# A change to a kernel

A Trainium2 kernel in raw Bass. Each change is traced through the code before it is run; then its result is given, and at the end why.

## The inputs

From the reference program:

~~~python
D_MODEL = 1024
BATCH = 1
SEQ = 512
DEPTH = 1
N_META = 16
BLOCK = 128
META_PAD = BLOCK - N_META
HEAD_DIM = 64
SB_HEADS = (D_MODEL // 2) // HEAD_DIM
RWKV_HEADS = (D_MODEL // 2) // HEAD_DIM
SB_WIDTH = SB_HEADS * HEAD_DIM
RWKV_WIDTH = RWKV_HEADS * HEAD_DIM
MIX_WIDTH = SB_WIDTH + RWKV_WIDTH
D_FF = 2816
W_LORA = 32
A_LORA = 32
G_LORA = 96
N_RWKV_COLS = 3 * RWKV_WIDTH + W_LORA + A_LORA + G_LORA
IN_COLS = 3 * SB_WIDTH + N_RWKV_COLS
RMS_EPS = 1e-6
LNX_EPS = 64e-5
GRID_W = 64
A_HEADS = 4
B_HEADS = 8
NA_ROWS_MAX = 8
NA_COLS = 16
C_HEADS = 8
C_KV_HEADS = 2
WINDOW = 128
T5_BUCKETS = 32
T5_MAX_DIST = 128
N_BRANCH = 3
BRANCH_W = 512
A_COLS = 3 * A_HEADS * 2 * HEAD_DIM
B_COLS = 3 * B_HEADS * HEAD_DIM
C_COLS = (C_HEADS + 2 * C_KV_HEADS) * HEAD_DIM
IN_COLS_2 = A_COLS + B_COLS + C_COLS
EPS = 1e-6
NEG = -1e30
_drawn_inputs = setup_inputs
def setup_inputs(seed=0):
    out = dict(first_inputs(seed))
    for name, value in second_inputs(seed + 1).items():
        if name != "x":
            out[name + "_2"] = value
    return out
def setup_inputs(seed=0):
    import zlib
    import numpy as np
    out = dict(_drawn_inputs(seed))
    spreads = {}
    factors = {'ffn1_norm': 4.651,
     'mix_norm': 2.909,
     'rwkv_w_up': 3.522,
     'rwkv_k_k': 20.167,
     'rwkv_k_a': 2.77,
     'rwkv_lnx_w': 21.291,
     'rwkv_lnx_b': 21.362,
     'ffn2_norm': 6.824,
     'lambda_q2_2': 4.614,
     'lambda_k2_2': 175.288,
     'subln_gain_2': 2.885,
     'sink_logits_2': 66.333,
     'norm_ffn2_2': 3.049}
    for name, (base, spread) in spreads.items():
        noise = np.random.default_rng([zlib.crc32(name.encode()), seed]).standard_normal(out[name].shape)
        drawn = base * np.exp(spread * noise) if base else spread * noise
        out[name] = __import__('jax').numpy.asarray(drawn.astype(out[name].dtype))
    for name, factor in factors.items():
        out[name] = (out[name] * factor).astype(out[name].dtype)
    return out
~~~

## The kernel

This version passes the check below. Parts that the changes do not touch are left out, as marked.

~~~python
import itertools
import math
from contextlib import ExitStack
import numpy as np
import concourse.bass as bass
from concourse import mybir
F32 = mybir.dt.float32
F32R = mybir.dt.float32r
ALU = mybir.AluOpType
ACT = mybir.ActivationFunctionType
AX = mybir.AxisListType
D = 1024
DT = D // 128
NM, SEQ = 16, 512
L = NM + SEQ
# ... lines 16 to 18 left out
HD = 64
# ... lines 20 to 23 left out
CH = 64
# ... lines 25 to 42 left out
LP = FRONT + L
VECS = {}
def _vec_columns():
    at = 0
# ... lines 47 to 105 left out
    steps = [("p", 0, 1), ("p", 0, 5), ("p", 0, 2), ("root", 0, 0), ("p", 0, 6)]
# ... lines 107 to 113 left out
    last = FT - 1
# ... lines 115 to 127 left out
    last = downs(2)
# ... lines 129 to 143 left out
        self.done, ring, steps = {}, [], 0
# ... lines 145 to 157 left out
        self.items, self.at, self.half, self.freed = [], {}, [], []
        pairs, last = [], 0
# ... lines 160 to 185 left out
        self.loads, self.slot, self.loaded, self.wait, self.width = [], {}, {}, {}, {}
        free = {x: (0, None) for x in range(NR)}
# ... lines 188 to 250 left out
        self.engine, self.sems, self.passed = engine, sems, {}
    def wait_ge(self, name, value):
        if value > self.passed.get(name, 0):
            self.passed[name] = value
            self.engine.wait_ge(self.sems[name], value + GOES_ON.get(name, ("", 0))[1])
def taken_in_turn(takes, slots):
    at = {}
    for i, (name, _) in enumerate(takes):
        at[name] = (i % slots, takes[i - slots][1] if i >= slots else ("load", 0))
    return at
def pairs_in_turn(takes, released, first=0):
    at = {}
    for i, (name, end) in enumerate(takes):
        pair = (first + i) % 4
        at[name] = (pair, (released[2 * pair], released[2 * pair + 1]))
# ... lines 266 to 341 left out
def build(nc, dram, out):
    ctx = ExitStack()
    with ctx:
        S = {name: ctx.enter_context(nc.semaphore("s_" + name)) for name in SEMAPHORES}
# ... lines 346 to 357 left out
        X, at = place("X", 0, DT, L)
        WR, at = place("WR", at, NR, SLOT)
        WH, at = place("WH", at, NSPLIT, SLOT, dtype=F32R)
        WL, at = place("WL", at, NSPLIT, SLOT, dtype=F32R)
        CST, at = place("CST", at, NCONST)
        VEC, at = place("VEC", at, NVEC)
        RT, at = place("RT", at, L)
        TMP, at = place("TMP", at, 4, L)
        SM, at = place("SM", at, 64)
        ENDS, at = place("ENDS", at, 4, 1 + SEQ // CH)
# ... lines 368 to 370 left out
        NHI, at = place("NHI", at, DT, L, dtype=F32R)
        NLO, at = place("NLO", at, DT, L, dtype=F32R)
        FREE = at
        ACC_2, _ = place("ACC_2", total_cols // 8 * 8 - 2 * L, L)
        ACC, _ = place("ACC", (total_cols - L) // 8 * 8, L)
        OPH, at = place("OPH", AT_N, 6, 4, HALF, dtype=F32R)
        OPL, at = place("OPL", at, 6, 4, HALF, dtype=F32R)
        HH_A, at = place("HH_A", at, HS // 2, L, dtype=F32R)
        FILLER, _ = place("FILLER", at, 512)
        HL_A, at = place("HL_A", at, HS // 2, L, dtype=F32R)
        T4H, at = place("T4H", at, 4, HALF, dtype=F32R)
        WH_LAST, at = place("WH_LAST", at, 512, dtype=F32R)
        WL_LAST, at = place("WL_LAST", at, 512, dtype=F32R)
        assert at <= FREE + 16 * L + 5 * SEQ
        HH_B, at = place("HH_B", FREE + 16 * L + 5 * SEQ, HS // 2, L, dtype=F32R)
        HL_B, at = place("HL_B", at, HS // 2, L, dtype=F32R)
        TMPU, at = place("TMPU", at, 2, L)
        META, at = place("META", at, 2, DT, NM)
        FOLD, at = place("FOLD", at, 24)
        T14, at = place("T14", FREE + 22 * L + 10 * SEQ, 4, HALF)
        G12, at = place("G12", at, 2, HALF)
        T2F, at = place("T2F", at, 4, HALF)
        T3F, at = place("T3F", at, 4, HALF)
        WR_MORE, _ = place("WR_MORE", at - 8 * HALF, NX, SLOT)
        SUMS, at = place("SUMS", at, 4, 512)
        T4L, at = place("T4L", at, 4, HALF, dtype=F32R)
        NEGS, at = place("NEGS", at, 4, 8)
        assert at <= total_cols // 8 * 8 - 2 * L
        PS = ctx.enter_context(nc.psum_tensor("PS", [128, 8, 512], F32))
        bias_rows = nc.dram_tensor("bias_rows", [2, 12, NREL], F32).ap()
        KEEP = FREE + DT * L
        Y_S, at = place("Y_S", FREE - 192, 4, L)
        AT_KAPPA = at
        assert AT_KAPPA + 4 * LP == KEEP
        QK, at = place("QK", KEEP, 8, L)
        V, AT_RKV = place("V", at, 5, 512)
        GAP = AT_RKV - AT_KAPPA
        CHANNELS, _ = place("CHANNELS", AT_KAPPA, 2 * GAP)
        BOTH = CHANNELS.rearrange("p (w n) -> p w n", w=2)
        AREA = CHANNELS[:, GAP:GAP + 12 * LP].rearrange("p (a n) -> p a n", a=12)
        KAPPA = CHANNELS[:, 0:4 * LP].rearrange("p (a n) -> p a n", a=4)
        RHO, BETA, VV = AREA[:, 0:4, :], AREA[:, 4:8, :], AREA[:, 8:12, :]
        WA, at = place("WA", AT_RKV + 12 * LP, L)
        XG, AFTER_XG = place("XG", at, L)
        RAW, at_t = place("RAW", AFTER_XG, 2, L + 1)
        AFTER, _ = place("AFTER", AFTER_XG, 1792)
        BONUS, AFTER_BONUS = place("BONUS", AFTER_XG, 4, L)
        CHI, AT_END = place("CHI", AFTER_BONUS, 4, LP)
        KAPPA_T, BETA_T, RHO_T, CHI_T, VV_T = (t[:, :, FRONT:LP] for t in (KAPPA, BETA, RHO, CHI, VV))
        LORA, at = place("LORA", AT_END, 2, 512)
        KROOT, at = place("KROOT", at, HALF)
        assert at <= total_cols
        T_EVEN, at = place("T_EVEN", FREE, 3, L)
        assert at <= AT_KAPPA
        T_LAST, at = place("T_LAST", at_t, L)
        assert at <= AFTER_BONUS
        WORK = [(T_EVEN[:, 0, :], T_EVEN[:, 1, :], T_EVEN[:, 2, :]), (TMP[:, 2, :], TMP[:, 3, :], T_LAST)]
        KEEPS, at = place("KEEPS", AT_N, 4, 1344)
        PROD, at = place("PROD", at, 1344)
        assert at <= FREE - 192
        RENEW, at = place("RENEW", AT_END, 1344)
        assert at <= total_cols
        TURNED = [TMP.rearrange("p a n -> p (a n)")[:, 0:1792], AFTER]
        LORA_G, at = place("LORA_G", AT_END, 512)
        SMALL_1, at = place("SMALL_1", at, 768)
        assert at <= total_cols
        chunk_homes, chunk_turned = [], []
# ... lines 438 to 449 left out
        at = chunk_home(0, AT_N, None)
        at = chunk_home(1, at, SMALL_1)
        at = chunk_home(2, at, flat_tmp[:, 0:768])
        assert at <= FREE - 192
        at = chunk_home(3, KEEP, flat_tmp[:, 768:1536])
        RS, SA = (flat_tmp[:, 1536 + 256 * i:1792 + 256 * i].rearrange("p (a n) -> p a n", a=4) for i in range(2))
        ST, at = place("ST", at, 2, 4, HD)
        STT, at = place("STT", at, 4, HD)
        BCV4, at = place("BCV4", at, 3, 4, HD)
        chunk_turned.append(BCV4)
        Y_R, _ = place("Y_R", AT_RKV - 4 * L, 4, L)
        assert at <= AT_RKV - 4 * L
        CEN, at = place("CEN", AFTER_BONUS, 4, L)
        HROOT, at = place("HROOT", at, 128)
        assert at <= AT_END
        YHI, _ = place("YHI", KEEP, DT, L, dtype=F32R)
        YLO, _ = place("YLO", AT_RKV, DT, L, dtype=F32R)
        QK2, at = place("QK2", FREE, 22, L)
        VA, at = place("VA", at, 5, 512)
        VB, at = place("VB", at, 5, 512)
        VC, AFTER_V = place("VC", at, 5, 128)
        ROWS, at = place("ROWS", AFTER_V, 2, NREL)
        HOT, at = place("HOT", at, NREL)
        TAB, at = place("TAB", at, 12)
        WIN, at = place("WIN", at, NREL)
        YL, at = place("YL", AFTER_V, 8, SEQ, dtype=F32R)
        VT, _ = place("VT", AFTER_V + 8 * SEQ - 64, 4, L)
        OA, at = place("OA", at, 16, 128)
        VMB, at = place("VMB", at, 6, 128)
        STAT, at = place("STAT", at, 6, 5, 2)
        NSINK, at = place("NSINK", at, NH)
        NORMS, at = place("NORMS", at, 4, 16)
        SQUARED, at = place("SQUARED", at, 128)
        assert at <= total_cols
        flat = TMP.rearrange("p a n -> p (a n)")
        VBO = flat[:, 0:1536].rearrange("p (a n) -> p a n", a=3)
        VCT = TMP[:, 3, :]
        YH, at = place("YH", FREE, 12, SEQ, dtype=F32R)
        MH, at = place("MH", at, DT, SEQ, dtype=F32R)
        ML_FIRST, _ = place("ML_FIRST", at, 2, SEQ, dtype=F32R)
        YL_C, at = place("YL_C", FREE + 22 * L, 4, SEQ, dtype=F32R)
        ML_REST, at = place("ML_REST", at, DT - 2, SEQ, dtype=F32R)
        ML = [ML_FIRST[:, m, :] if m < 2 else ML_REST[:, m - 2, :] for m in range(DT)]
        assert at <= AFTER_V - 640
        P, at = place("P", AT_N, 6, L)
        PT, at = place("PT", at, 2, 896)
        HANK, at = place("HANK", at, 2, 912)
# ... lines 497 to 499 left out
        def cst(name, rows=128, cols=128):
            return CST[0:rows, CONSTS[name]:CONSTS[name] + cols]
# ... lines 502 to 981 left out
        def pe_square_sums(e, q, f, src, k, opens=False):
# ... lines 983 to 986 left out
            for t in ((4, 3) if f == 2 else (s,)):
# ... lines 988 to 994 left out
                for i, a, n in tiles_in(R):
                    last = e.matmul(at[:, i:i + 1], data[:, a:a + 128], cst("ones", 128, 1), start=opens, stop=k == DT - 1,
                                    skip_group_check=True)
# ... lines 998 to 1229 left out
        def dve_second_tile(e, q, f, n):
# ... lines 1231 to 1234 left out
            for x in range(2):
                src = PS[:, du_bank(n, 4), 0:wide(R)] if x == 0 else half_of(u if n % 2 else t, R, 1)
# ... lines 1237 to 1345 left out
        def pe_end(e, q):
            _, free = pair_of["down", 3, 2, DT - 1]
# ... lines 1348 to 1394 left out
        def pe_values(e, q, name, cols):
            per = SLOT // cols
            taken = [pair_of[name, x] for x in range(3)]
# ... lines 1398 to 1412 left out
        def act_values(e, q, name, cols, dst, s, done, between=None):
# ... lines 1414 to 1420 left out
            for t, (a, n) in enumerate(TOK):
                pair, _ = pair_of[name, t // 2]
# ... lines 1423 to 1429 left out
        def dve_grid_head(e, q, name, i, at, by):
            pair, _ = pair_of["head", "qk2", i]
# ... lines 1432 to 1566 left out
        def dve_shift(e, q, j, unit):
            name, i = unit
            if name == "in_wag":
                rows, mu, dst = ((64, vec("mu_wa", 0, 0, 64), WA[0:64, :]), (96, vec("mu_g", 0, 0, 96), XG[0:96, :]))[i]
            else:
                rows, mu, dst = 128, vec("mu", i), (RHO_T, CHI_T, VV_T)[i // 4][:, i % 4, :]
# ... lines 1573 to 1700 left out
        def pe_breaking(e, q):
            q.wait_ge("v_out", 5)
            for kind, p, x, y in sb_order:
# ... lines 1704 to 1728 left out
                if kind == "v":
# ... lines 1730 to 1736 left out
                    for n, t, at, o, w in pieces:
                        for half in range(2):
                            h = 2 * p + half
                            last = e.matmul(PS[HD * half:HD * half + HD, 7, o:o + w], V[0:n, t, h * HD:(h + 1) * HD],
                                            TURNED[half][0:n, at:at + w], start=t == 0, stop=t == 4,
                                            skip_group_check=True)
                    last.then_inc(S["sb_val"], 1)
        def act_breaking(e, q):
            for name, made in ("chi", 4), ("rho", 4), ("beta", 4), ("kappa", 8):
                q.wait_ge(name, made)
            for kind, p, x, y in sb_order:
# ... lines 1748 to 1755 left out
                if kind == "t":
# ... lines 1757 to 1761 left out
                    e.activation(TURNED[x][0:rows, at:at + w], PS[0:rows, 4 + n % 3, 0:w],
                                 ACT.Copy).then_inc(S["sb_pt"], 1)
        def dve_breaking(e, q):
# ... lines 1765 to 1767 left out
            def copied(p):
                q.wait_ge("sb_val", p + 1)
                e.tensor_copy(Y_S[:, p, NM:L], PS[:, 7, 0:SEQ]).then_inc(S["sb_copy"], 1)
            for h in range(NH):
# ... lines 1772 to 1774 left out
                e.tensor_tensor_scan(PROD[:, ::-1], KEEPS[:, h % 4, ::-1], RENEW[:, ::-1], 0.0, ALU.mult,
                                     ALU.add).then_inc(S["sb_scan"], 1)
# ... lines 1777 to 1783 left out
        def pool_breaking(e, q):
# ... lines 1785 to 1787 left out
            for k, at in enumerate((143, 415, 943, 1343)):
                q.wait_ge("sb_ends", k + 1)
                e.memset(RENEW[:, at:at + 1], 1.0).then_inc(S["sb_ends"], 1)
            q.wait_ge("sb_z", 24)
            e.memset(ST[:, 0], 0.0).then_inc(S["cleared"], 1)
# ... lines 1793 to 1832 stand in the diff
            return m.unsqueeze(1).broadcast_to([128, 4, CH * n])
        heads_in_turn = [(p, slice(HD * half, HD * half + HD), slice(HD - HD * half, 2 * HD - HD * half))
                         for p in range(4) for half in range(2)]
        def wide_of_pairs(t):
            return t.rearrange("p a w n -> p a (w n)")
        def pe_rwkv(e, q):
            q.wait_ge("beta", 4)
            q.wait_ge("kappa", 8)
            q.wait_ge("ends", 4)
            q.wait_ge("chi", 4)
# ... lines 1843 to 1877 stand in the diff
                                    last = e.matmul(PS[HD:128, bank, at:at + 64], src[HD:128, p, tok],
# ... lines 1879 to 1967 stand in the diff
            for c, k in mixed_order:
                NB, XC, TU, LT, PM, VH = chunk_homes[c % 4]
                BCV = chunk_turned[c % 5]
                if k == 1:
                    if c == 0:
                        for g in range(2):
                            q.wait_ge("turned", g + 1)
# ... lines 1975 to 1990 stand in the diff
                if 3 <= k < 13 and k % 2 == 1:
                    x = (k - 3) // 2
                    q.wait_ge("half", pm_at[c, x])
                    e.activation(PM, four(chunk_bank["half", c, x][0]), ACT.Copy).then_inc(S["pm"], 1)
                if k == 14:
                    q.wait_ge("solved", c + 1)
                    q.wait_ge("outs", c - 1)
                    e.activation(SA, four(chunk_bank["solve", c][0]), ACT.Copy, scale=-1.0).then_inc(S["sa"], 1)
# ... lines 1999 to 2016 stand in the diff
                    mask = CST[:, CHUNK["first_t"]:CHUNK["first_t"] + 2 * CH].rearrange("p (w n) -> p w n", w=2)
                    bank = chunk_bank["tus", c][0]
                    e.tensor_tensor(TU, PS[:, bank:bank + 2, 0:256].rearrange("p w (a n) -> p w a n", a=4),
                                    mask.unsqueeze(2).broadcast_to([128, 2, 4, CH]), ALU.mult).then_inc(S["t1"], 1)
                    q.wait_ge("t1", c + 1)
                    ident = CST[:, CHUNK["ident"]:CHUNK["ident"] + CH].unsqueeze(1).broadcast_to([128, 8, CH])
                    both = TU.rearrange("p w a n -> p (w a) n")
                    e.tensor_tensor(both, both, ident, ALU.add).then_inc(S["tu"], 1)
                if 3 <= k < 13 and k % 2 == 0:
                    x = (k - 4) // 2
                    bank = chunk_bank["corner", c, x][0]
                    q.wait_ge("corner", tu_at[c, x + 1] - sum(1 for (c2, y), n in tu_at.items()
                                                              if y == 0 and n < tu_at[c, x + 1]))
                    if x < 4:
                        both = TU.rearrange("p w a n -> p w (a n)")
                        e.tensor_tensor(both, both, PS[:, bank:bank + 2, 0:256], ALU.add).then_inc(S["tu"], 1)
                    else:
                        e.tensor_tensor(TU[:, 1], TU[:, 1], four(bank + 1), ALU.add).then_inc(S["tu"], 1)
# ... lines 2035 to 2041 stand in the diff
                if k == 13:
# ... lines 2043 to 2051 stand in the diff
                                    ALU.mult).then_inc(S["state"], 1)
        def pool_rwkv(e, q):
            q.wait_ge("rho", 4)
            for c, k in mixed_order:
                NB, XC, TU, LT, PM, VH = chunk_homes[c % 4]
                BCV = chunk_turned[c % 5]
                if 3 <= k < 13 and k % 2 == 1:
                    x = (k - 3) // 2
                    q.wait_ge("nb", c + 1)
                    q.wait_ge("half", pm_at[c, x - 1] if x else 0)
                    q.wait_ge("lt", pm_at[c, x] - 1)
                    e.tensor_tensor(LT, NB[:, :, 0], chunk_const(f"level_{LEVELS[x]}"), ALU.mult).then_inc(S["lt"], 1)
# ... lines 2064 to 2067 left out
        def pe_out_part(e, q, m, k, first):
# ... lines 2069 to 2072 left out
            hi, lo = YHI[:, k, NM:L], YLO[:, k, NM:L]
            o = PS[:, out_bank("w_out", m), :]
            e.matmul(o, wh, hi, start=first, stop=False, skip_group_check=True)
            e.matmul(o, wh, lo, start=False, stop=False, skip_group_check=True)
# ... lines 2077 to 2083 stand in the diff
            for c in range(4):
                q.wait_ge("csq", c + 1)
                for a in range(4):
                    last = e.matmul(PS[32 * a:32 * a + 32, SUM_BANK, 0:128], cst("head_of")[:, 32 * c:32 * c + 32],
# ... lines 2088 to 2093 left out
            for c in range(4):
                for a in range(4):
                    rows = slice(32 * a, 32 * a + 8)
                    last = e.matmul(PS[:, CEN_BANK[a], 128 * c:128 * c + 128], cst(f"of_head_{c}")[rows, :],
                                    HROOT[rows, :], start=c == 0, stop=True, skip_group_check=True)
# ... lines 2099 to 2101 left out
            for c in range(4):
# ... lines 2103 to 2107 left out
                        pe_out_part(e, q, 2, k, k == 0)
                if c >= 2:
                    q.wait_ge("fin", c - 1)
                e.matmul(PS[:, GATE_BANK[c], :], LORA_G[0:96, 128 * c:128 * c + 128], XG[0:96, NM:L], start=True,
# ... lines 2112 to 2118 stand in the diff
            for c in range(4):
                e.activation(CEN[:, c, NM:L], PS[:, CEN_BANK[c], :], ACT.Copy, scale=vec("lnx_w", c)).then_inc(S["mean"], 1)
            q.wait_ge("m2", 1)
            e.activation(HROOT, PS[:, SUM_BANK, 0:128], ACT.Sqrt, bias=EPSV[:, 1:2], scale=1.0 / HD).then_inc(S["sdev"], 1)
            for c in range(4):
                q.wait_ge("fin", c + 1)
                e.activation(YHI[:, 4 + c, NM:L], Y_R[:, c, NM:L], ACT.Copy).then_inc(S["y_hi"], 1)
# ... lines 2126 to 2132 stand in the diff
                e.tensor_tensor(YLO[:, k, NM:L], Y_S[:, k, NM:L], YHI[:, k, NM:L].bitcast(F32),
                                ALU.subtract).then_inc(S["y_lo"], 1)
            q.wait_ge("sdev", 1)
            e.reciprocal(HROOT, HROOT).then_inc(S["srec"], 1)
# ... lines 2137 to 2140 left out
            def finish(c):
                q.wait_ge("nt1", c + 1)
                q.wait_ge("bonus", c + 1)
                e.scalar_tensor_tensor(out=CEN[:, c, NM:L], in0=CEN[:, c, NM:L], scalar=vec("lnx_b", c),
                                       in1=BONUS[:, c, NM:L], op0=ALU.add, op1=ALU.add).then_inc(S["nt2"], 1)
                q.wait_ge("nt2", c + 1)
                q.wait_ge("gated", c + 1)
                e.tensor_tensor(Y_R[:, c, NM:L], CEN[:, c, NM:L], PS[:, GATE_BANK[c], :], ALU.mult).then_inc(S["fin"], 1)
            def rest(c):
                q.wait_ge("y_hi", 4 + c + 1)
                e.tensor_tensor(YLO[:, 4 + c, NM:L], Y_R[:, c, NM:L], YHI[:, 4 + c, NM:L].bitcast(F32),
# ... lines 2152 to 2232 left out
        def act_project_2(e, q):
            for i, name in enumerate(heads_2):
# ... lines 2235 to 2242 left out
                if i == 20:
                    for t, cols in enumerate(grid_tiles):
                        n = cols.stop - cols.start
                        dst = VB[0:n, t, :] if t < 5 else VBO[:, t - 5, :]
# ... lines 2247 to 2250 left out
                if i == C_LAST:
                    pair, _ = pair_of["c_t",]
# ... lines 2253 to 2580 left out
        def sync_strip(e, q, kind, h):
# ... lines 2582 to 2589 left out
            for row, head, first, dims, at, n in pieces:
                src = bass.AP(tensor=bias_rows.tensor, offset=(row * 12 + head) * NREL + first, ap=[[1, 128]] + dims)
                dst = HANK[:, s % 2, at:at + n]
                if len(dims) == 2:
                    dst = dst.rearrange("p (a b) -> p a b", b=dims[1][1])
# ... lines 2595 to 2899 left out
~~~

## The check

Each version is built for the chip and then run in the instruction-level simulator with its race detector on. The run must end, and the outputs must be finite and agree with the reference within bounds. A version can fail by a data race, a semaphore race, a deadlock, NaN or inf, wrong values, a read of memory that it has not written, or a refusal by the build. The simulator fills memory that was never written with NaN and refuses most reads of bytes that still belong to an earlier tile.

## Change 1, to the kernel above

~~~diff
--- before.py
+++ after.py
@@ -1793,40 +1793,48 @@
             q.wait_ge("sb_scan", 8)
             e.dma_start(LORA_G[0:96, :], dram["g_up"]).then_inc(S["gate_up"], 16)
         mixed_order = [(c, r - 4 * c) for r in range(4 * 8 + 16) for c in range(9) if 0 <= r - 4 * c < 16]
+        TURNED_AT = {1: 2, 2: 0, 3: 1}
         def turned_out(c, g):
-            return "bcv", 2 + 6 * c + (2 * g + 2 if c < 8 else g + 1)
+            at = (1, 2, 0)[g]
+            return "bcv", 2 + 6 * c + (2 * at + 2 if c < 8 else at + 1)
+        GROWTH_BANK = 3
         chunk_takes, two_takes, tu_at = [], [], {}
         pm_at, tus = {}, 0
-        for c, k in mixed_order:
-            if k == 0:
-                chunk_takes += [(("nb", c), ("nb", c + 1)), (("xc", c), ("xc", c + 1))]
-            if k == 1:
-                tus += 1
-                tu_at[c, 0] = tus
-                two_takes.append((("tus", c), ("t1", c + 1)))
-                if c == 0:
-                    chunk_takes += [(("first", g), ("bcv", g + 1)) for g in range(2)]
-                chunk_takes += [(("tr", c, g), turned_out(c, g)) for g in range(3)]
-            if k == 2:
-                chunk_takes.append((("xv", c), ("vh", c + 1)))
-            if 3 <= k < 13 and k % 2 == 1:
-                pm_at[c, (k - 3) // 2] = len(pm_at) + 1
-                chunk_takes.append((("half", c, (k - 3) // 2), ("pm", len(pm_at))))
-            if 3 <= k < 13 and k % 2 == 0:
-                tus += 1
-                tu_at[c, (k - 2) // 2] = tus
-                two_takes.append((("corner", c, (k - 4) // 2), ("tu", tus)))
-            if k == 12 and 2 <= c < 6:
-                chunk_takes.append((("bs", c - 2), ("bonus", c - 1)))
-            if k == 13:
-                chunk_takes.append((("ks", c), ("rs", c + 1)))
-            if k == 14:
-                chunk_takes.append((("solve", c), ("sa", c + 1)))
-            if k == 15:
-                chunk_takes += [(("update", c), ("grown", c + 1))]
-                if c > 0:
-                    chunk_takes += [(("outs", c), ("yb", c))]
-        chunk_bank = taken_in_turn(chunk_takes, 4)
+        for r in range(4 * 8 + 16):
+            steps = {k: (r - k) // 4 for k in range(r % 4, 16, 4) if 0 <= r - k < 36}
+            for k in sorted(steps, reverse=True):
+                c = steps[k]
+                if k == 13:
+                    chunk_takes.append((("ks", c), ("rs", c + 1)))
+                if k == 14:
+                    chunk_takes.append((("solve", c), ("sa", c + 1)))
+                    if 2 in steps:
+                        chunk_takes.append((("xc", steps[2]), ("xc", steps[2] + 1)))
+                if 3 <= k < 13 and k % 2 == 1:
+                    pm_at[c, (k - 3) // 2] = len(pm_at) + 1
+                    chunk_takes.append((("half", c, (k - 3) // 2), ("pm", len(pm_at))))
+                if 3 <= k < 13 and k % 2 == 0:
+                    tus += 1
+                    tu_at[c, (k - 2) // 2] = tus
+                    two_takes.append((("corner", c, (k - 4) // 2), ("tu", tus)))
+                if k == 0:
+                    chunk_takes.append((("nb", c), ("nb", c + 1)))
+                if k == 0 and 4 in steps or k == 4 and 0 not in steps:
+                    chunk_takes.append((("xv", steps[4]), ("vh", steps[4] + 1)))
+                if k == 1:
+                    tus += 1
+                    tu_at[c, 0] = tus
+                    two_takes.append((("tus", c), ("t1", c + 1)))
+                    if c == 0:
+                        chunk_takes += [(("first", g), ("bcv", g + 1)) for g in range(2)]
+                if k == 2 and 14 not in steps:
+                    chunk_takes.append((("xc", c), ("xc", c + 1)))
+                if k in TURNED_AT:
+                    chunk_takes.append((("tr", c, TURNED_AT[k]), turned_out(c, TURNED_AT[k])))
+                if k == 3 and 2 <= steps.get(11, 0) < 6:
+                    c = steps[11]
+                    chunk_takes.append((("bs", c - 2), ("bonus", c - 1)))
+        chunk_bank = taken_in_turn(chunk_takes, 3)
         chunk_bank.update({name: (4 + 2 * i, free) for name, (i, free) in taken_in_turn(two_takes, 2).items()})
         def chunk_const(name, n=1):
             m = CST[:, CHUNK[name]:CHUNK[name] + CH * n]
@@ -1843,35 +1851,107 @@
             q.wait_ge("rho", 4)
             q.wait_ge("cleared", 4)
             q.wait_ge("sb_keep", 24)
-            for c, k in mixed_order:
-                NB, XC, TU, LT, PM, VH = chunk_homes[c % 4]
+            def tokens_of(c):
+                return slice(CH * c, CH * c + CH)
+            def taken(*name):
+                bank, free = chunk_bank[name]
+                q.wait_ge(*free)
+                return bank
+            def half_ready(c, x):
+                q.wait_ge("lt", pm_at[c, x])
+                q.wait_ge("tu", tu_at[c, x])
+                return taken("half", c, x)
+            def half_product(c, bank, p, f, u):
+                TU, LT = chunk_homes[c % 4][2:4]
+                return e.matmul(PS[u, bank, 64 * p:64 * p + 64], LT[f, p], TU[f, 0, p], start=p == 0, stop=True,
+                                skip_group_check=True)
+            def scores_product(c, bank, left, p, f):
+                return e.matmul(PS[f, bank, 128 * p:128 * p + 128].rearrange("p (w n) -> p w n", w=2),
+                                left[f, p, tokens_of(c)], BOTH[f, :, LP * p + CH * c:LP * p + CH * c + CH],
+                                start=p == 0, stop=True, skip_group_check=True)
+            def growth_product(c, x, p, f):
                 BCV = chunk_turned[c % 5]
-                tok = slice(CH * c, CH * c + CH)
-                S0 = ST[:, c % 2]
-                if k == 0:
-                    for name, left, sem in (("nb", BETA, "scored"), ("xc", CHI, "scored")):
-                        bank, free = chunk_bank[name, c]
-                        q.wait_ge(*free)
-                        for p, f, u in heads_in_turn:
-                            last = e.matmul(PS[f, bank, 128 * p:128 * p + 128].rearrange("p (w n) -> p w n", w=2),
-                                            left[f, p, tok], BOTH[f, :, LP * p + CH * c:LP * p + CH * c + CH],
-                                            start=p == 0, stop=True, skip_group_check=True)
-                        last.then_inc(S[sem], 1)
-                if k == 1:
-                    bank, free = chunk_bank["tus", c]
-                    q.wait_ge("sb_pt", 32)
-                    q.wait_ge("sb_copy", 4)
-                    q.wait_ge(*free)
-                    for w in range(2):
-                        for p, f, u in heads_in_turn:
-                            left, right, o = (KAPPA, BETA, f) if w == 0 else (BETA, KAPPA, u)
-                            last = e.matmul(PS[o, bank + w, 64 * p:64 * p + 64], left[f, p, tok], right[f, p, tok],
-                                            start=p == 0, stop=True, skip_group_check=True)
-                    last.then_inc(S["fscored"], 1)
+                left, right = ((BCV[f, 1, p], BCV[f, 2, p]), (BCV[f, 0, p], SA[f, p]))[x]
+                return e.matmul(PS[f, GROWTH_BANK, 64 * p:64 * p + 64], left, right, start=x == 0 and p == 0,
+                                stop=x == 1, skip_group_check=True)
+            def outs_product(c, x, p, f):
+                NB, XC = chunk_homes[c % 4][0:2]
+                left, right = ((ST[f, c % 2, p], RHO[f, p, tokens_of(c)]), (chunk_turned[c % 5][f, 2, p], XC[f, p, 1]),
+                               (SA[f, p], NB[f, p, 1]))[x]
+                return e.matmul(PS[f, GROWTH_BANK, 256 + 64 * p:320 + 64 * p], left, right,
+                                start=c == 8 and x == 0 and p == 0, stop=x == 2, skip_group_check=True)
+            def corner(c, x):
+                TU, _, PM = chunk_homes[c % 4][2:5]
+                q.wait_ge("pm", pm_at[c, x])
+                bank = taken("corner", c, x)
+                for p, f, u in heads_in_turn:
+                    if x < 4:
+                        e.matmul(PS[f, bank, 64 * p:64 * p + 64], TU[u, 1, p], PM[u, p], start=p == 0,
+                                 stop=True, skip_group_check=True)
+                    last = e.matmul(PS[u, bank + 1, 64 * p:64 * p + 64], PM[u, p], TU[u, 1, p], start=p == 0,
+                                    stop=True, skip_group_check=True)
+                last.then_inc(S["corner"], 1)
+            def turn(c, g):
+                bank = taken("tr", c, g)
+                width = 2 * CH if c < 8 else CH
+                for p in range(4):
+                    last = e.transpose(PS[0:width, bank, 128 * p:128 * p + 128],
+                                       (BETA, CHI, VV)[g][:, p, CH * c:CH * c + width], cst("ident"))
+                last.then_inc(S["turned"], 1)
+            def with_scores(steps):
+                if 12 in steps:
+                    corner(steps[12], 4)
+                if 8 in steps:
+                    corner(steps[8], 2)
+                if 4 in steps:
+                    corner(steps[4], 0)
+                new, old = steps.get(0), steps.get(4)
+                if new is not None:
+                    bank = taken("nb", new)
+                if old is not None:
+                    q.wait_ge("xc", old + 1)
+                    q.wait_ge(*turned_out(old, 2))
+                    values_bank = taken("xv", old)
+                for p, f, u in heads_in_turn:
+                    if new is not None:
+                        scored = scores_product(new, bank, BETA, p, f)
+                    if old is not None:
+                        seen = e.matmul(PS[u, values_bank, 64 * p:64 * p + 64], chunk_homes[old % 4][1][f, p, 0],
+                                        chunk_turned[old % 5][f, 2, p], start=p == 0, stop=True, skip_group_check=True)
+                if new is not None:
+                    scored.then_inc(S["scored"], 1)
+                if old is not None:
+                    seen.then_inc(S["xv"], 1)
+            def with_state(steps):
+                late = steps.get(13)
+                if late is not None:
+                    q.wait_ge("state", late)
+                    bank = taken("ks", late)
+                    q.wait_ge("grown", min(late, 1))
+                    q.wait_ge("yb", max(late - 1, 0))
+                    for p, f, u in heads_in_turn:
+                        kept = e.matmul(PS[u, bank, 64 * p:64 * p + 64], KAPPA[f, p, tokens_of(late)],
+                                        ST[f, late % 2, p], start=p == 0, stop=True, skip_group_check=True)
+                        if late < 8:
+                            growth_product(late, 0, p, f)
+                    kept.then_inc(S["ks"], 1)
+                for k, x in (9, 0), (5, 1):
+                    c = steps.get(k)
+                    if c is not None:
+                        bank = half_ready(c, (k - 3) // 2)
+                    for p, f, u in heads_in_turn:
+                        if c is not None:
+                            halved = half_product(c, bank, p, f, u)
+                        if late:
+                            outs_product(late, x, p, f)
+                    if c is not None:
+                        halved.then_inc(S["half"], 1)
+                c = steps.get(1)
+                if c is not None:
+                    tok = tokens_of(c)
                     if c == 0:
                         for g, parts in enumerate(((BETA, CHI), (VV,))):
-                            bank, free = chunk_bank["first", g]
-                            q.wait_ge(*free)
+                            bank = taken("first", g)
                             for w, src in enumerate(parts):
                                 for p in range(4):
                                     at = 256 * w + 64 * p
@@ -1879,89 +1959,84 @@
                                                     CST[HD:128, CHUNK["ident"]:CHUNK["ident"] + HD],
                                                     start=p == w == 0, stop=True, skip_group_check=True)
                             last.then_inc(S["turned"], 1)
-                    width = 2 * CH if c < 8 else CH
-                    for g, src in enumerate((BETA, CHI, VV)):
-                        bank, free = chunk_bank["tr", c, g]
-                        q.wait_ge(*free)
-                        for p in range(4):
-                            last = e.transpose(PS[0:width, bank, 128 * p:128 * p + 128],
-                                               src[:, p, CH * c:CH * c + width], cst("ident"))
-                        last.then_inc(S["turned"], 1)
-                if k == 2:
-                    bank, free = chunk_bank["xv", c]
-                    q.wait_ge("xc", c + 1)
-                    q.wait_ge(*turned_out(c, 2))
-                    q.wait_ge(*free)
+                    q.wait_ge("sb_pt", 32)
+                    q.wait_ge("sb_copy", 4)
+                    bank = taken("tus", c)
                     for p, f, u in heads_in_turn:
-                        last = e.matmul(PS[u, bank, 64 * p:64 * p + 64], XC[f, p, 0], BCV[f, 2, p], start=p == 0,
-                                        stop=True, skip_group_check=True)
-                    last.then_inc(S["xv"], 1)
-                if 3 <= k < 13 and k % 2 == 1:
-                    x = (k - 3) // 2
-                    bank, free = chunk_bank["half", c, x]
-                    q.wait_ge("lt", pm_at[c, x])
-                    q.wait_ge("tu", tu_at[c, x])
-                    q.wait_ge(*free)
+                        e.matmul(PS[f, bank, 64 * p:64 * p + 64], KAPPA[f, p, tok], BETA[f, p, tok],
+                                 start=p == 0, stop=True, skip_group_check=True)
+                        last = e.matmul(PS[u, bank + 1, 64 * p:64 * p + 64], BETA[f, p, tok], KAPPA[f, p, tok],
+                                        start=p == 0, stop=True, skip_group_check=True)
+                    last.then_inc(S["fscored"], 1)
+                    turn(c, 2)
+            def with_solve(steps):
+                late, new = steps.get(14), steps.get(2)
+                if late is not None:
+                    q.wait_ge("rs", late + 1)
+                    q.wait_ge("tu", tu_at[late, 5])
+                    solve_bank = taken("solve", late)
+                if new is not None:
+                    bank = taken("xc", new)
+                for p, f, u in heads_in_turn:
+                    if late is not None:
+                        solved = e.matmul(PS[f, solve_bank, 64 * p:64 * p + 64], chunk_homes[late % 4][2][u, 1, p],
+                                          RS[u, p], start=p == 0, stop=True, skip_group_check=True)
+                    if new is not None:
+                        scored = scores_product(new, bank, CHI, p, f)
+                if late is not None:
+                    solved.then_inc(S["solved"], 1)
+                if new is not None:
+                    scored.then_inc(S["scored"], 1)
+                if 10 in steps:
+                    corner(steps[10], 3)
+                if 6 in steps:
+                    corner(steps[6], 1)
+                if new is not None:
+                    turn(new, 0)
+            def with_growth(steps):
+                late = steps.get(15)
+                if late is not None:
+                    q.wait_ge("sa", late + 1)
+                c = steps.get(11)
+                if c is not None:
+                    bank = half_ready(c, 4)
+                for p, f, u in heads_in_turn:
+                    if c is not None:
+                        halved = half_product(c, bank, p, f, u)
+                    if late is not None and late < 8:
+                        grown = growth_product(late, 1, p, f)
+                if c is not None:
+                    halved.then_inc(S["half"], 1)
+                if late is not None and late < 8:
+                    grown.then_inc(S["updated"], 1)
+                c = steps.get(7)
+                if c is not None:
+                    bank = half_ready(c, 2)
+                for p, f, u in heads_in_turn:
+                    if c is not None:
+                        halved = half_product(c, bank, p, f, u)
+                    if late:
+                        seen = outs_product(late, 2, p, f)
+                if c is not None:
+                    halved.then_inc(S["half"], 1)
+                if late:
+                    seen.then_inc(S["outs"], 1)
+                c = steps.get(3)
+                if c is not None:
+                    bank = half_ready(c, 0)
                     for p, f, u in heads_in_turn:
-                        last = e.matmul(PS[u, bank, 64 * p:64 * p + 64], LT[f, p], TU[f, 0, p], start=p == 0,
-                                        stop=True, skip_group_check=True)
-                    last.then_inc(S["half"], 1)
-                if 3 <= k < 13 and k % 2 == 0:
-                    x = (k - 4) // 2
-                    bank, free = chunk_bank["corner", c, x]
-                    q.wait_ge("pm", pm_at[c, x])
-                    q.wait_ge(*free)
-                    for p, f, u in heads_in_turn:
-                        if x < 4:
-                            e.matmul(PS[f, bank, 64 * p:64 * p + 64], TU[u, 1, p], PM[u, p], start=p == 0,
-                                     stop=True, skip_group_check=True)
-                        last = e.matmul(PS[u, bank + 1, 64 * p:64 * p + 64], PM[u, p], TU[u, 1, p], start=p == 0,
-                                        stop=True, skip_group_check=True)
-                    last.then_inc(S["corner"], 1)
-                if k == 12 and 2 <= c < 6:
-                    bank, free = chunk_bank["bs", c - 2]
-                    q.wait_ge("rk", c - 1)
-                    q.wait_ge(*free)
-                    e.matmul(PS[:, bank, 0:SEQ], cst("pair_ones"), BONUS[:, c - 2, NM:L], start=True,
-                             stop=True).then_inc(S["rkb"], 1)
-                if k == 13:
-                    bank, free = chunk_bank["ks", c]
-                    q.wait_ge("state", c)
-                    q.wait_ge(*free)
-                    for p, f, u in heads_in_turn:
-                        last = e.matmul(PS[u, bank, 64 * p:64 * p + 64], KAPPA[f, p, tok], S0[f, p], start=p == 0,
-                                        stop=True, skip_group_check=True)
-                    last.then_inc(S["ks"], 1)
-                if k == 14:
-                    bank, free = chunk_bank["solve", c]
-                    q.wait_ge("rs", c + 1)
-                    q.wait_ge("tu", tu_at[c, 5])
-                    q.wait_ge(*free)
-                    for p, f, u in heads_in_turn:
-                        last = e.matmul(PS[f, bank, 64 * p:64 * p + 64], TU[u, 1, p], RS[u, p], start=p == 0,
-                                        stop=True, skip_group_check=True)
-                    last.then_inc(S["solved"], 1)
-                if k == 15:
-                    bank, free = chunk_bank["update", c]
-                    q.wait_ge(*free)
-                    for p, f, u in heads_in_turn:
-                        e.matmul(PS[f, bank, 64 * p:64 * p + 64], BCV[f, 1, p], BCV[f, 2, p], start=p == 0,
-                                 stop=False, skip_group_check=True)
-                    q.wait_ge("sa", c + 1)
-                    for p, f, u in heads_in_turn:
-                        last = e.matmul(PS[f, bank, 64 * p:64 * p + 64], BCV[f, 0, p], SA[f, p], start=False,
-                                        stop=True, skip_group_check=True)
-                    last.then_inc(S["updated"], 1)
-                    if c > 0:
-                        bank, free = chunk_bank["outs", c]
-                        q.wait_ge(*free)
-                        for w in range(3):
-                            for p, f, u in heads_in_turn:
-                                left, right = ((S0[f, p], RHO[f, p, tok]), (BCV[f, 2, p], XC[f, p, 1]),
-                                               (SA[f, p], NB[f, p, 1]))[w]
-                                last = e.matmul(PS[f, bank, 64 * p:64 * p + 64], left, right, start=p == w == 0,
-                                                stop=w == 2, skip_group_check=True)
-                        last.then_inc(S["outs"], 1)
+                        halved = half_product(c, bank, p, f, u)
+                    halved.then_inc(S["half"], 1)
+                    turn(c, 1)
+                    c = steps.get(11, 0)
+                    if 2 <= c < 6:
+                        bank = taken("bs", c - 2)
+                        q.wait_ge("rk", c - 1)
+                        e.matmul(PS[:, bank, 0:SEQ], cst("pair_ones"), BONUS[:, c - 2, NM:L], start=True,
+                                 stop=True).then_inc(S["rkb"], 1)
+            for r in range(4 * 8 + 16):
+                steps = {k: (r - k) // 4 for k in range(r % 4, 16, 4) if 0 <= r - k < 36}
+                (with_scores, with_state, with_solve, with_growth)[r % 4](steps)
         def four(bank, w=64):
             return PS[:, bank, 0:4 * w].rearrange("p (a n) -> p a n", a=4)
         def act_rwkv(e, q):
@@ -1975,16 +2050,17 @@
                             at = BCV[HD:128, 2 * g:2 * g + 2 - g].rearrange("p w a n -> p (w a n)")
                             e.activation(at, PS[HD:128, chunk_bank["first", g][0], 0:512 - 256 * g],
                                          ACT.Copy).then_inc(S["bcv"], 1)
-                    for g in range(3):
-                        turned = four(chunk_bank["tr", c, g][0], 128)
-                        q.wait_ge("turned", 2 + 3 * c + g + 1)
-                        q.wait_ge("updated", c - 3)
-                        q.wait_ge("outs", c - 4)
-                        e.activation(BCV[0:HD, g], turned[0:HD, :, 0:HD], ACT.Copy).then_inc(S["bcv"], 1)
-                        if c < 8:
-                            e.activation(chunk_turned[(c + 1) % 5][HD:128, g], turned[HD:128, :, HD:128],
-                                         ACT.Copy).then_inc(S["bcv"], 1)
-                if k == 2:
+                if k in TURNED_AT:
+                    g = TURNED_AT[k]
+                    turned = four(chunk_bank["tr", c, g][0], 128)
+                    q.wait_ge("turned", 2 + 3 * c + k)
+                    q.wait_ge("updated", c - 3)
+                    q.wait_ge("outs", c - 4)
+                    e.activation(BCV[0:HD, g], turned[0:HD, :, 0:HD], ACT.Copy).then_inc(S["bcv"], 1)
+                    if c < 8:
+                        e.activation(chunk_turned[(c + 1) % 5][HD:128, g], turned[HD:128, :, HD:128],
+                                     ACT.Copy).then_inc(S["bcv"], 1)
+                if k == 4:
                     q.wait_ge("xv", c + 1)
                     q.wait_ge("rs", c - 3)
                     e.activation(VH, four(chunk_bank["xv", c][0]), ACT.Copy).then_inc(S["vh"], 1)
@@ -1999,18 +2075,20 @@
                 if k == 15 and c > 0:
                     t0 = NM + CH * (c - 1)
                     q.wait_ge("outs", c)
-                    e.activation(Y_R[:, :, t0:t0 + CH], four(chunk_bank["outs", c][0]), ACT.Copy).then_inc(S["yb"], 1)
+                    q.wait_ge("grown", min(c + 1, 8))
+                    e.activation(Y_R[:, :, t0:t0 + CH], PS[:, GROWTH_BANK, 256:512].rearrange("p (a n) -> p a n", a=4),
+                                 ACT.Copy).then_inc(S["yb"], 1)
         def dve_rwkv(e, q):
             for c, k in mixed_order:
                 NB, XC, TU, LT, PM, VH = chunk_homes[c % 4]
                 BCV = chunk_turned[c % 5]
-                if k == 0:
-                    for w, (name, dst, mask) in enumerate((("nb", NB, "neg_strict"), ("xc", XC, "strict"))):
-                        q.wait_ge("scored", 2 * c + w + 1)
-                        q.wait_ge("outs", c - 4)
-                        q.wait_ge("lt", pm_at[c - 4, 4] if c >= 4 else 0)
-                        e.tensor_tensor(wide_of_pairs(dst), four(chunk_bank[name, c][0], 128), chunk_const(mask, 2),
-                                        ALU.mult).then_inc(S[name], 1)
+                if k in (0, 2):
+                    name, dst, mask = (("nb", NB, "neg_strict"), ("xc", XC, "strict"))[k // 2]
+                    q.wait_ge("scored", 2 * c + k // 2 + 1)
+                    q.wait_ge("outs", c - 4)
+                    q.wait_ge("lt", pm_at[c - 4, 4] if c >= 4 else 0)
+                    e.tensor_tensor(wide_of_pairs(dst), four(chunk_bank[name, c][0], 128), chunk_const(mask, 2),
+                                    ALU.mult).then_inc(S[name], 1)
                 if k == 1:
                     q.wait_ge("fscored", c + 1)
                     q.wait_ge("solved", c - 3)
@@ -2035,7 +2113,7 @@
                 if k == 9 and 2 <= c < 6:
                     e.scalar_tensor_tensor(out=BONUS[:, c - 2, NM:L], in0=RHO_T[:, c - 2, NM:L], scalar=vec("r_k", c - 2),
                                            in1=CHI_T[:, c - 2, NM:L], op0=ALU.mult, op1=ALU.mult).then_inc(S["rk"], 1)
-                if k == 12 and 2 <= c < 6:
+                if k == 11 and 2 <= c < 6:
                     q.wait_ge("rkb", c - 1)
                     e.tensor_tensor(BONUS[:, c - 2, NM:L], VV_T[:, c - 2, NM:L], PS[:, chunk_bank["bs", c - 2][0], 0:SEQ],
                                     ALU.mult).then_inc(S["bonus"], 1)
@@ -2043,9 +2121,10 @@
                     q.wait_ge("ks", c + 1)
                     q.wait_ge("vh", c + 1)
                     e.tensor_tensor(RS, four(chunk_bank["ks", c][0]), VH, ALU.add).then_inc(S["rs"], 1)
-                if k == 15:
+                if k == 15 and c < 8:
                     q.wait_ge("updated", c + 1)
-                    e.tensor_tensor(STT, four(chunk_bank["update", c][0]), ST[:, c % 2], ALU.add).then_inc(S["grown"], 1)
+                    q.wait_ge("outs", c)
+                    e.tensor_tensor(STT, four(GROWTH_BANK), ST[:, c % 2], ALU.add).then_inc(S["grown"], 1)
                     q.wait_ge("grown", c + 1)
                     q.wait_ge("outs", c - 1)
                     e.tensor_tensor(ST[:, 1 - c % 2], STT, ENDS[:, :, c:c + 1].broadcast_to([128, 4, HD]),
@@ -2077,7 +2156,7 @@
             return e.matmul(o, wl, hi, start=False, stop=k == DT - 1, skip_group_check=True)
         def pe_head_norm(e, q):
             q.wait_ge("yb", 8)
-            q.wait_ge("state", 9)
+            q.wait_ge("state", 8)
             for c in range(4):
                 e.matmul(PS[:, CEN_BANK[c], :], cst("center"), Y_R[:, c, NM:L], start=True,
                          stop=True).then_inc(S["m1"], 1)
@@ -2112,7 +2191,7 @@
                          stop=True).then_inc(S["gated"], 1)
         def act_head_norm(e, q):
             act_split(e, q, U["w_out", 2])
-            q.wait_ge("state", 9)
+            q.wait_ge("state", 8)
             for c in range(4):
                 q.wait_ge("m1", c + 1)
                 e.activation(TMP[:, c, NM:L], PS[:, CEN_BANK[c], :], ACT.Square).then_inc(S["csq"], 1)
@@ -2126,7 +2205,7 @@
         def dve_head_norm(e, q):
             dve_split(e, q, U["w_out", 2])
             q.wait_ge("outs", 8)
-            q.wait_ge("state", 9)
+            q.wait_ge("state", 8)
             for k in range(4):
                 e.tensor_copy(YHI[:, k, NM:L], Y_S[:, k, NM:L]).then_inc(S["y_hi"], 1)
                 q.wait_ge("y_hi", k + 1)
~~~

### Trace

1. The hunks in order.
 - Take tables: `chunk_takes` is rebuilt by round r, highest k first, over 3 slots (banks 0-2). Bank 3 becomes `GROWTH_BANK`. `turned_out` is permuted, and "xc" moves to k=2, "xv" to k=4, "tr" to k=1,2,3, "bs" to k=3 (with 11). "update" and "outs" leave the rotation.
 - `pe_rwkv` is rewritten as four round bodies: `with_scores`, `with_state`, `with_solve`, `with_growth`.
 - `act_rwkv`: turned copies at k=1,2,3, `vh` at k=4, `yb` from bank 3 columns 256:512 behind a "grown" wait.
 - `dve_rwkv`: xc at k=2, bonus at k=11, growth only for c<8 with an "outs" wait.
 - Head norm: three waits on state drop from 9 to 8.

2. Turned numbering. PE increments "turned" twice for "first", then `turn(c,2)` at k=1, `turn(c,0)` at k=2, `turn(c,1)` at k=3. Rounds 4c+1..4c+3 precede 4c+5, so chunk c's counts are 2+3c+1..+3, equal to `2 + 3 * c + k`. Each waits for the right product.

3. Bcv numbering. Each turn with c<8 gives two increments. After g at position `at`, the count is 2+6c+2at+2, with `at`=(1,2,0)[g], matching order 2,0,1. For c=8 it is 50+at+1. This closes for `turned_out(old, 2)`: at=0, count 2+6c+2.

4. Does xv read the lower 64 rows of BCV safely? For chunk c, rows HD:128 are written while turning c-1 (or "first" at c=0), at earlier rounds on the same ACT stream. `turned_out(c,2)` follows both, and "bcv" is incremented only by ACT in order. For growth, `growth_product(late,0)` needs BCV g=1 and g=2; it sits at k=13 behind "state" and "ks". Is g=1 (k=3) waited? The bank that held ("tr",c,1) is retaken within a few takes, and that taker waits turned_out(c,1). Rounds 4c+3 to 4c+13 hold far more than three takes, so PE has passed it. Closed.

5. Order of PE issue against take order, by `r % 4`.
 - r%4=0: takes by descending k: corners 12, 8, 4 (two_takes), then nb with xv when 0 is present: at k=4 "0 not in steps" fails, at k=0 nb is appended then xv. PE takes nb, then xv. Match. Steps 0 and 4 both present gives xv(steps[4]).
 - r%4=1: ks(13), half(9), half(5), then k=1: tus; first; tr(c,2). PE: ks, half 9, half 5, first, tus (separate table), turn. Match.
 - r%4=2: solve(14), xc if 2 present, corners 10, 6, then at k=2 "14 not in steps" xc; tr(c,0). PE: solve, xc, corner 10, 6, turn. Match; the corners use the other table.
 - r%4=3: half 11, half 7, half 3, tr(c,1), bs. PE: half 11, half 7, half 3, turn, bs. Match. In the bs branch `c = steps[11]` is rebound after tr is appended. Could bs be lost? It needs chunk 2..5 at k=11 with chunk 4..7 at k=3, which is always present.

6. Numbering of pm and tu. In a round `pm_at` counts 9 before 5, and 11, 7, 3. ACT and DVE iterate `mixed_order`: r ascending, c ascending. Ascending c at fixed r means descending k, so the order is the same. For `tu_at` the r%4=1 round has only k=1 (k=9, 5, 13 are odd). Corners 12, 8, 4 descend. Match. DVE's corner wait subtracts the tus counted before it, unaffected. Round 0 has k=0 only; fine.

7. Is the ks bank freed by "rs" c+1, with DVE at k=13 needing ks and vh? vh at k=4 is nine rounds earlier. "xc" release by `xc` c+1: DVE k=2. "bs" release: bonus c-1 with c=steps[11], so chunk c-2 gives count c-1. DVE at k=11 waits rkb c-1. rk comes at k=9, two rounds earlier. Does that DVE step precede something PE needs first? In round r, DVE handles k=15, 11, 7, 3. k=11 waits for rkb, issued last in PE's round, after half 7 and half 3. These need `lt` (Pool) and tu (earlier rounds), and outs needs `sa`. half 7's bank free is an earlier "pm", bcv, or sa. DVE at k=7 and k=3 has no printed work, since corners are even. No cycle. "bs" take is freed three takes later, in the next round (nb, xv or ks); DVE bonus precedes.

8. Deadlock in the state loop. DVE k=15 waits updated c+1 and outs c. For c=8 no growth. PE round 4c+15: sa c+1 from ACT k=14 needs solved. Then half 11, grown, updated; half 7 and outs. outs needs nothing from grown(c). Round r=4c+17 is k=13 of chunk c+1: PE waits state(c+1), "grown" min(late,1), "yb" late-1. ACT yb(c) waits outs c and grown c+1. DVE grown(c) depends on updated, outs. Then ACT yb increments to c. For late=c+1, yb ≥ c. Good. ACT in round 4c+15: k=15, yb first, then k=11 pm etc. It waits for grown, which DVE does at its k=15, first in its round. DVE's earlier round items: k=14 round has xc at k=2 and corners 10, 6, needing PE round 4c+14. PE round 4c+15 half 11 bank free could need an item of the previous round. PE outs come after half 7, whose take may wait on slot free three takes earlier: half 7's predecessors are half 11, tr(c,0), xc: earlier round items. half 3's predecessor three back is tr of the previous round: bcv on ACT round 14. turn(c,1) waits pm for half 11, which ACT reaches after yb, and yb needs outs, already issued. No cycle. The growth's early waits are satisfied.

9. PSUM bank 3 sharing. `start=x == 0 and p == 0` for growth on columns 0:256. By the Trainium skill's PSUM page, a first_mm clears the bits of the whole bank in the quadrants written. Heads half 0 and 1 of p=0 write partitions 0-63 and 64-127, each clearing its own quadrants. outs uses no start for c<8; its columns' bits are cleared by that start and its first write overwrites. Order: growth x=0 all at k=13 ks loop, then outs x=0 with half 9, x=1 with half 5 in the same round; the clear comes before any outs. outs x=0 overwrites, x=1 adds, x=2 adds. For c=8 no growth; outs starts itself with c==8, p==0. For late=0 no outs. Do the heads of p>0 come after p=0 of the same half? Yes, per `heads_in_turn`. Does x=1 of growth (round 15) lack a start: bits set, adds. Good.

10. Bank 3 collision. DVE reads 0:256 after updated and outs, so PE has ceased writing the bank. ACT reads 256:512 after grown min(c+1,8), so DVE's read is done; for c=8 DVE reads nothing. PE rewrites at late after state late (DVE done) and yb late-1. For late=1 yb ≥ 0, grown ≥ 1: no ACT read of c=0. First use, late=0: `state` 0 and no wait; bank 3's earlier user is the breaking phase. Banks there printed are `4 + n % 3` and 7 for transposed weights and values, others left out; scores may sit in 0-3, and `sb_keep` 24 is kept, besides which 13 rounds pass. Does "sb_copy" 4 (bank 7) come before tus? It is waited before `taken("tus", c)`, still before the first use of 4-7. Corner 0 comes later.

11. Removed readers. SA at act k=14 waits `outs` c-1 and solved; growth x=1 of c-1 precedes outs c-1 in PE order. For c=1, outs 0 is no wait: SA of chunk 0 is read by growth 0. SA(1) needs solved(1), which follows ks(1), behind state 1, behind updated 1. Closed. NB/XC rewritten for chunk c at DVE k=0 waits outs c-4, i.e. through chunk c-4, and lt; XC[.,0] is read by xv(c-4), which long precedes its outs. For c=4: outs 0, no wait, NB(0) read by Pool through lt; XC(0,0) read by xv(0): is DVE ordered after it? DVE RS(0) waits vh 1 in round 13, before round 16. Good. ST[:, 1 - c%2] overwrite waits outs c-1, and ks(c-1) is earlier by solved; now outs(c) x=0 reads c%2. Closed.

12. BCV overwrite. ACT at k=1..3 of c writes `chunk_turned[(c+1)%5]`, last used by chunk c-4: waits updated c-3 and outs c-4 (chunk c-4). These are rounds 4c-1, before 4c+1. c=8: `updated` 5. Updated now reaches 8 only, and outs 8; no wait exceeds. BCV4 of chunk 8 is rows 0:64 and HD:128 from c=7; fine. Chunk 8's width is CH; rows written match f both halves.

13. VH at k=4 waits rs c-3: chunk c-4's RS at round 4c-3, earlier. PM: corner reads PM; VH home unchanged. RS single buffer: overwritten at k=13 after ks(c), after state c, after solve(c-1). Good. TU rewrite waits solved c-3. LT: Pool waits half before.

14. Head norm: state ends at 8 as c<8 growth. CEN_BANK reads and PE writes: ACT's yb 8 waited; ACT and DVE wait state 8 and outs 8. DVE `outs` 8 then writes YHI at KEEP, over chunk home 3, and ACT's YHI writes go over ST. Does ST have a reader left? outs 8 ends PE's reads, since growth was earlier. ACT's SA, VH are earlier on PE's dependence. STT reads are DVE's own. DVE's last `state` write of ST is waited. HROOT/CEN overlay BONUS successors, unchanged. Do the PE writes to CEN_BANK meet an unfinished read? PE waited yb 8, and the last takes (solve 8: sa 9; half) were consumed on the path to outs 8; unconsumed takes do not remain, as bonus finished by round 31.

15. Semaphores: "yb" (ACT), "grown" (DVE) and "outs" (PE) each still have one incrementing engine as printed. `e.wait_ge` values of c-4 below zero pass via `passed.get(name, 0)`. "grown" final is 8 rather than 9; in the printed lines waits on it are at most 8. The release of ("update"...) is gone.

16. The race detector on direct same-engine orders: xc rewriting after Pool is unaffected. PE's `corner` reads TU and PM with PM released by pm only, while TU must be at tu state x: the corner needs half x, which waited tu_at[c,x]. PE passed that wait earlier in its queue. The outs read NB/XC/SA: NB waited? PE waited nb by bank reuse, and `lt` waits nb. VH and RS pass through rs. Closed. The outs x=0 read of ST is behind state. The state waits of late=8 are 8, met.

17. Forecast. Take order, counts and clears agree on every traced trip. The riskiest new access is the shared growth/outs bank 3, closed by the outs wait on DVE, the grown wait on ACT and the yb wait on PE. The use of bank 3 before round 13 in the breaking phase rests on left-out lines. The expectation is a pass.

Verdict before the run: it passes the check (chance of passing: 82 in 100).

### Result

The version passed the check. It also gave the right result on a Trainium2 chip.

## Why change 1 passed

A near version failed with a data race:

~~~text
PsumBankConflict: PSUM bank conflict (core 0): PE WRITE(PS) and the earlier DVE READ(PS) both use PSUM bank 3, partitions 0-31, and nothing orders them: the earlier instruction is DVE instruction #640 and engine PE is only synchronized with DVE instructions through #639.
Prior Instruction I-26872 : DVE TensorTensor wait:S[s_updated]>=2 out=[dt.float32@STT_121_set:[[256, 128], [1, 256]]] in=[dt.float32@PS_set+1536:[[4096, 128], [1, 256]], dt.float32@ST_120_set+256:[[512, 128], [1, 256]]] op=AluOpType.add  update:S[s_grown]++1
[cut]
~~~

From that version to this one:

~~~diff
--- before.py
+++ after.py
@@ -2124,4 +2124,5 @@
                 if k == 15 and c < 8:
                     q.wait_ge("updated", c + 1)
+                    q.wait_ge("outs", c)
                     e.tensor_tensor(STT, four(GROWTH_BANK), ST[:, c % 2], ALU.add).then_inc(S["grown"], 1)
                     q.wait_ge("grown", c + 1)
~~~

The easiest place to break was bank 3, which growth (columns 0:256) and outs (columns 256:512) now share. In `with_growth`, PE raises "updated" on its last growth matmul, then still issues `seen = outs_product(late, 2, p, f)` into the same bank. "updated" therefore does not mean that PE has left the bank.

DVE's `q.wait_ge("outs", c)` holds its read of `four(GROWTH_BANK)` until the last of those matmuls completes. After that read, "grown" orders ACT's read, and "state", "grown" and "yb" order PE's next writes.

The near version lacks only that wait. Its message shows the DVE add gated by `S[s_updated]>=2`, so c = 1. It reads PS from offset 1536 = 3 × 512 (bank 3) and ST at 256, which is `ST[:, 1]`, and it raises `s_grown`. A PE write to bank 3, partitions 0-31, is unordered with it. The message as cut does not name that write. By the printed code it is `outs_product(1, 2, …)`: PE's earlier writes to the bank are ordered by "updated", and its next ones wait for "state" 2, which DVE raises after this add.

The rule is in the message, and the Trainium skill's PSUM page agrees: two engines may not touch one bank × quadrant unordered, even at disjoint columns.

Bits also hold. Growth's start at p = 0 clears the quadrants before outs begins, and chunk 8 starts its own group.

The trace in hindsight. The forecast was right. Step 10 decided it: "DVE reads 0:256 after updated and outs, so PE has ceased writing the bank" is exactly what the near version loses; step 9's account of starts and bits also holds.

Step 7 is false at "half 7's bank free is an earlier "pm", bcv, or sa": in the bs rounds the take three back is xc, released by DVE at k=2 of the previous round, as step 8 has it. It is also false at "three takes later, in the next round": the takes after bs are nb, xv, ks, so ks reuses the slot two rounds on. Step 11 puts the rewrite of XC at k=0, but the new code does it at k=2, behind the same waits. Step 12 names BCV4 for chunk 8, but `chunk_turned[c % 5]` gives it entry 3, and BCV4 is the last entry, 4. Step 13's "Pool waits half before" does not hold at x=0, where that wait is 0; there "nb" orders LT, since DVE raises it after PE's scores for the chunk, which follow the last half of chunk c-4. None of these alters the outcome.

Step 10's doubt about the breaking phase's use of bank 3 rested on left-out lines; the passing run settles it for this version.

To carry over. When two matmul groups of different readiness are merged into one PSUM bank × quadrant, check that each reader waits for the last matmul into it that does not itself wait for that read, not only for the group whose columns it reads.
